# A change to a kernel

A Trainium2 kernel in Tile. Each change is traced through the code before it is run; then its result is given, and at the end why.

## The inputs

From the reference program:

~~~python
D_MODEL = 1024
BATCH = 1
SEQ = 256
DEPTH = 2
MLA_HEADS = 8
QK_NOPE_DIM = 64
QK_ROPE_DIM = 32
V_HEAD_DIM = 64
QK_HEAD_DIM = QK_NOPE_DIM + QK_ROPE_DIM
Q_LORA_RANK = D_MODEL // 4
KV_LORA_RANK = D_MODEL // 8
ROPE_BASE = 10000.0
Q_BLOCK = 128
LRU_WIDTH = D_MODEL // 2
LRU_HEADS = 8
LRU_HEAD_DIM = LRU_WIDTH // LRU_HEADS
CONV_WIDTH = 4
LRU_C = 8.0
IN_SPLITS = (Q_LORA_RANK, KV_LORA_RANK, QK_ROPE_DIM, LRU_WIDTH, LRU_WIDTH, D_MODEL, D_MODEL)
D_IN = sum(IN_SPLITS)
D_FF = 11 * D_MODEL // 4
N_EXPERTS = 8
TOP_K = 2
D_FF_EXPERT = 7 * D_MODEL // 2
MOE_BLOCK = 256
N_DENSE = (DEPTH + 1) // 2
N_MOE = DEPTH // 2
RMS_EPS = 1e-6
kernel_name = 'hybrid_mla_rglru_moe_block'
~~~

The reference program's inputs, by name, type and shape:

~~~text
x: float32 [1, 256, 1024]
positions: int32 [1, 256]
norm1_g: float32 [2, 1024]
w_in: float32 [2, 1024, 3488]
q_norm_g: float32 [2, 256]
w_uq: float32 [2, 256, 768]
kv_norm_g: float32 [2, 128]
w_ukv: float32 [2, 128, 1024]
qk_q_g: float32 [2, 96]
qk_k_g: float32 [2, 96]
w_up_attn: float32 [2, 512, 1024]
conv_w: float32 [2, 4, 512]
conv_b: float32 [2, 512]
w_rg: float32 [2, 8, 64, 64]
b_rg: float32 [2, 512]
w_ig: float32 [2, 8, 64, 64]
b_ig: float32 [2, 512]
lru_lambda: float32 [2, 512]
w_up_lru: float32 [2, 512, 1024]
w_o: float32 [2, 1024, 1024]
norm2_g: float32 [2, 1024]
ffn_w_gate: float32 [1, 1024, 2816]
ffn_w_up: float32 [1, 1024, 2816]
ffn_w_down: float32 [1, 2816, 1024]
moe_router: float32 [1, 1024, 8]
moe_w_gate: float32 [1, 8, 1024, 3584]
moe_w_up: float32 [1, 8, 1024, 3584]
moe_w_down: float32 [1, 8, 3584, 1024]
~~~

## The kernel

This version passes the check below. Parts that the changes do not touch are left out, as marked.

~~~python
import math
from contextlib import ExitStack
import concourse.bass as bass
import concourse.tile as tile
from concourse import mybir
from concourse.bass import ds
from concourse._compat import with_exitstack
from concourse.masks import make_identity
F32 = mybir.dt.float32
F32R = mybir.dt.float32r
BF16 = mybir.dt.bfloat16
I32 = mybir.dt.int32
U32 = mybir.dt.uint32
AF = mybir.ActivationFunctionType
OP = mybir.AluOpType
AX = mybir.AxisListType
PSUM = bass.MemoryType.PSUM
EPS = 1e-6
D, S, H = 1024, 256, 8
DB = D // 128
NOPE, ROPE, VD = 64, 32, 64
QD = NOPE + ROPE
QR, KVR = 256, 128
LW = 512
FF = 2816
# ... lines 26 to 32 stand in the diff
def f32(ap):
    return ap.bitcast(F32)
@with_exitstack
def trunk_kernel(ctx: ExitStack, tc: tile.TileContext, x, positions, norm1_g, w_in, q_norm_g, w_uq,
                 kv_norm_g, w_ukv, qk_q_g, qk_k_g, w_up_attn, conv_w, conv_b, w_rg, b_rg, w_ig, b_ig,
                 lru_lambda, w_up_lru, w_o, norm2_g, ffn_w_gate, ffn_w_up, ffn_w_down, moe_router,
                 moe_w_gate, moe_w_up, moe_w_down, out):
    nc = tc.nc
    V, A, PE, G, SP = nc.vector, nc.scalar, nc.tensor, nc.gpsimd, nc.sync
    DIN = w_in.shape[2]
    def pool(name, side=None, bufs=1, space=None):
        kw = dict(name=name, bufs=bufs, reuse_waits="tile")
# ... lines 45 to 50 left out
    psum = pool("psum", space=PSUM)
    hl = pool("hl", "left")
    rawA = pool("rawA", "left")
    raw_pools = [rawA]
    n_raw = [0]
    def bank(tag="mm", shape=(128, 512), name="bk"):
        t = psum.tile([128, 512], F32, name=name, tag=tag, bufs=4)
        return t
    def raw_tile(cols=4096):
        n_raw[0] += 1
        if len(raw_pools) > 1 and n_raw[0] % (NRAW_A + NRAW_B) >= NRAW_A:
            return raw_pools[1].tile([128, 4096], F32, name="raw", tag="rawB", bufs=NRAW_B)
        return rawA.tile([128, 4096], F32, name="raw", tag="rawA", bufs=NRAW_A)
    def load(src, offset, row, rows_of, cols):
        t = raw_tile()
# ... lines 66 to 72 stand in the diff
        lo = hl.tile([128, 1024], F32R, name="wl", tag="wl", bufs=NPIECE)
# ... lines 74 to 80 stand in the diff
        V.tensor_sub(lo, src, f32(hi))
    def mm3(o, l, r, start, stop, **kw):
        PE.matmul(o, l[0], r[0], start=start, stop=False, **kw)
        PE.matmul(o, l[0], r[1], start=False, stop=False, **kw)
        PE.matmul(o, l[1], r[0], start=False, stop=stop, **kw)
    xin = pool("xin", "right")
# ... lines 87 to 122 stand in the diff
        for i, ap in enumerate((qk_q_g, qk_k_g)):
            G.dma_start(grope[:, i], dram(ap, NOPE, [[0, 128], [QD, 2], [1, ROPE]]))
        pos_i = consts.tile([128, 2], I32, name="pos_i")
        G.dma_start(pos_i, dram(positions, 0, [[1, 128], [128, 2]]))
        import numpy as np
        inv = (np.float32(10000.0) ** (-np.arange(0, ROPE, 2, dtype=np.float32) / np.float32(ROPE))).astype(np.float32)
        invt = consts.tile([128, 16], F32, name="invt")
        for j in range(16):
            G.memset(invt[:, j:j + 1], float(inv[j]))
        pos_f = consts.tile([128, 2], F32, name="pos_f")
        V.tensor_copy(pos_f, pos_i)
        ang = consts.tile([128, 2, 2, 16], F32, name="ang")
        kk = consts.tile([128, 2, 2, 16], F32, name="kk")
        for t in range(2):
            for c in range(2):
                V.tensor_scalar(ang[:, t, c], invt, pos_f[:, t:t + 1], None, op0=OP.mult)
                V.tensor_scalar(kk[:, t, c], ang[:, t, c], 1.0 / (2 * math.pi), 0.25 if c == 0 else 0.0,
                                op0=OP.mult, op1=OP.add)
        V.tensor_scalar(kk, kk, 12582912.0, None, op0=OP.add)
        V.tensor_scalar(kk, kk, 12582912.0, None, op0=OP.subtract)
# ... lines 143 to 146 left out
        for c in (c1, c2, c3):
            V.scalar_tensor_tensor(ang, kk, -c, ang, op0=OP.mult, op1=OP.add)
        for t in range(2):
            V.tensor_scalar(ang[:, t, 0], ang[:, t, 0], math.pi / 2, None, op0=OP.add)
        V.tensor_scalar(ang, ang, 3.1415925, -3.1415925, op0=OP.min, op1=OP.max)
        cs = consts.tile([128, 2, 2, 16], F32, name="cs")
        A.activation(cs, ang, AF.Sin)
        for l in range(2):
            for i in range(2):
                rt = consts.tile([128, 2, 2, 2, 16], F32, name=f"rtab{l}{i}")
                for t in range(2):
                    g = grope[:, i, l].rearrange("p (h j) -> p h j", h=2)
                    V.tensor_tensor(rt[:, t], cs[:, t][:, :, None, :].to_broadcast([128, 2, 2, 16]),
                                    g[:, None].to_broadcast([128, 2, 2, 16]), op=OP.mult)
                cst["rtab", l, i] = rt
        gqk = consts.tile([128, 2], F32, name="gqk")
        V.memset(gqk, 1.0)
        V.tensor_mul(gqk[:NOPE], col("qg", 0, 2)[:NOPE], col("kg", 0, 2)[:NOPE])
        cmask = consts.tile([128, 128], F32, name="cmask")
        G.memset(cmask, 0.0)
        G.affine_select(out=cmask, in_=cmask, compare_op=OP.is_ge, fill=NEG, base=0, pattern=[[-1, 128]],
                        channel_multiplier=1)
        zr = consts.tile([128, 128], F32R, name="zr")
# ... lines 170 to 176 stand in the diff
        V.tensor_scalar(den, ex, 2.0, None, op0=OP.add)
        V.reciprocal(den, den)
        sv = consts.tile([128, 8], F32, name="sv")
        V.tensor_mul(sv, ex, den)
        s2 = consts.tile([128, 8], F32, name="s2")
        V.tensor_mul(s2, sv, sv)
        hr = consts.tile([128, 8], F32, name="hr")
        V.memset(hr, 2.0 / 17)
        for k in range(7, -1, -1):
            V.tensor_mul(hr, hr, s2)
            V.tensor_scalar(hr, hr, 2.0 / (2 * k + 1), None, op0=OP.add)
        V.tensor_mul(hr, hr, sv)
        nz = consts.tile([128, 8], F32, name="nz")
        V.tensor_scalar(nz, lam, -1.0, 0.0, op0=OP.mult, op1=OP.max)
        V.tensor_add(hr, hr, nz)
        lc = consts.tile([128, 3, 8], F32, name="lc")
        V.tensor_scalar(lc[:, 0], hr, -8.0, None, op0=OP.mult)
        V.tensor_scalar(lc[:, 1], hr, 8.0, None, op0=OP.mult)
        V.tensor_scalar(lc[:, 2], hr, -16.0, None, op0=OP.mult)
        cst.update(gqk=gqk, cmask=cmask, zr=zr, lc=lc)
    def rsqrt(pl, m, n, name):
        g = pl.tile([128, n], I32, name="rg_i", tag=f"rg_i{name}")
        y = f32(g)
        a = pl.tile([128, n], F32, name="rg_a", tag=f"rg_a{name}")
        V.tensor_scalar(g, m.bitcast(I32), 1, None, op0=OP.logical_shift_right)
        V.tensor_scalar(g, g, -1.0, float(0x5f3759df), op0=OP.mult, op1=OP.add)
        for k in range(3):
            G.tensor_mul(a, m, y)
            G.tensor_mul(a, a, y)
            G.tensor_scalar(a, a, -0.5, 1.5, op0=OP.mult, op1=OP.add)
            G.tensor_mul(m if k == 2 else y, y, a)
    class Norm:
        def __init__(self, pl, gname, l, bcast=True):
            self.g, self.l, self.pl, self.bcast = gname, l, pl, bcast
            self.h = (pl.tile([128, DB, S], F32R, name="hh", tag="hh"), pl.tile([128, DB, S], F32R, name="hlo", tag="hlo"))
            self.acc = pl.tile([128, S], F32, name="nacc", tag="nacc")
        def block(self, j):
            g = col(self.g, self.l * DB + j)
# ... lines 215 to 221 stand in the diff
            ps = bank(tag)
# ... lines 223 to 229 stand in the diff
                for t in range(2):
                    PE.transpose(pb[:, t * 128:(t + 1) * 128], self.rs[:, t:t + 1].to_broadcast([128, 128]), ident)
                self.rb = self.pl.tile([128, S], F32, name="rb", tag="rb")
                V.tensor_copy(self.rb, pb[:, :S])
    norm_pool = pool("norm", "left")
    def load_small(tile_, src, offset, row, rows_of, cols, eng=None):
        (eng or SP).dma_start(tile_, dram(src, offset, [[row, 128], [128 * row, rows_of], [1, cols]]))
    def mixer(l, norm, norm_out):
        mb = pool(f"mixB{l}", "left")
# ... lines 239 to 253 stand in the diff
                    mm3(a[:, :S], (ph[:, j], pl[:, j]), (hh[:, j], lo[:, j]), j == 0, j == DB - 1)
            if pair[0] == 0:
                norm.scales()
                rb = norm.rb
            for c, a in zip(pair, accs):
                if c == 288:
                    krT = ma.tile([128, S], F32, name="krT", tag="csq", bufs=3)
                    V.tensor_mul(krT, a[:, :S], rb)
                    continue
                b = c // 128
                V.tensor_mul(cq[:, b], a[:, :S], rb)
                sq = ma.tile([128, S], F32, name="csq", tag="csq", bufs=3)
                A.activation(sq, cq[:, b], AF.Square, scale=1.0 / 16 if b < 2 else 1.0)
                A.activation(cq[:, b], cq[:, b], AF.Copy, scale=col("qn", 2 * l + b) if b < 2 else col("kvn", l))
# ... lines 268 to 273 stand in the diff
        bd = []
        for w in (w_rg, w_ig):
            b = ma.tile([128, 4, 128], F32, name="bd", tag="bd", bufs=2)
            G.memset(b, 0.0)
            for s in range(2):
# ... lines 279 to 310 stand in the diff
            s4 = src.rearrange("p n (h j) -> p n h j", h=2)
            V.tensor_tensor(ra, s4, tab[:, None, 0].to_broadcast([128, n, 2, 16]), op=OP.mult)
# ... lines 313 to 343 stand in the diff
            ms = ma.tile([128, H], F32, name="msk", tag="msk", bufs=2)
# ... lines 345 to 445 stand in the diff
            for k in range(2):
                b = 2 * hb + k
                cw = [col("cw", l * 16 + i * 4 + b) for i in range(4)]
                V.tensor_scalar(xc[:, k], xl[:, b], cw[3], col("cb", l * 4 + b), op0=OP.mult, op1=OP.add)
                for i in range(3):
# ... lines 451 to 491 stand in the diff
        ml = mc.tile([128, DB, S], F32R, name="ml")
        if l == 1:
            raw_pools.append(pool("rawB", "right"))
        wb = load(w_up_lru, l * LW * D, D, 4, D)
        wa = load(w_up_attn, l * LW * D, D, 4, D)
        for j2 in range(4):
            c = slice(j2 * 256, (j2 + 1) * 256)
            bh, bl = split(wb[:, :, c])
            ah, al = split(wa[:, :, c])
            for jj in range(2):
                j = j2 * 2 + jj
                q = slice(jj * 128, (jj + 1) * 128)
                pb = bank()
                for k in range(4):
                    mm3(pb[:, :S], (bh[:, k, q], bl[:, k, q]), (yh[:, k], yl[:, k]), k == 0, k == 3)
                pa = bank()
                for k in range(4):
                    mm3(pa[:, :S], (ah[:, k, q], al[:, k, q]), (oh[:, k], ol[:, k]), k == 0, k == 3)
                V.tensor_mul(sgb[:, j], pb[:, :S], sgb[:, j])
                V.tensor_mul(sga[:, j], pa[:, :S], sga[:, j])
                V.tensor_add(sga[:, j], sga[:, j], sgb[:, j])
                split_act(mh[:, j], ml[:, j], sga[:, j])
        for n in range(2):
            w = load(w_o, l * D * D + n * CH, D, DB, CH)
            for b in range(4):
                ph, pl = split(w[:, :, b * 128:(b + 1) * 128])
                a = bank()
                for j in range(DB):
                    mm3(a[:, :S], (ph[:, j], pl[:, j]), (mh[:, j], ml[:, j]), j == 0, j == DB - 1)
                V.tensor_add(xT[:, n * 4 + b], xT[:, n * 4 + b], a[:, :S])
                norm_out.block(n * 4 + b)
        mc.release()
        mb.release()
    def ffn(l, norm, norm_out):
        fp = pool(f"ffn{l}", "left")
        base = (l // 2) * D * FF
        hh, lo = norm.h
        zr = cst["zr"]
        ya = [bank("at") for _ in range(4)]
        for k in range(4):
            PE.matmul(ya[k], zr, hh[:, 0:2].rearrange("p a b -> p (a b)"), start=True, stop=False,
                      skip_group_check=True)
        chunks = [(f0, min(CH, FF - f0)) for f0 in range(0, FF, CH)]
        def down(f0, n, ah, al):
            nb = n // 128
            w = load(ffn_w_down, base + f0 * D, D, nb, D)
            last = f0 + n == FF
            for k in range(4):
                ph, pl = split(w[:, :, k * 256:(k + 1) * 256])
                for jj in range(2):
                    q = slice(jj * 128, (jj + 1) * 128)
                    for f in range(nb):
                        mm3(ya[k][:, jj * S:(jj + 1) * S], (ph[:, f, q], pl[:, f, q]), (ah[:, f], al[:, f]), False,
                            last and jj == 1 and f == nb - 1, skip_group_check=True)
                if last:
                    for jj in range(2):
                        j = 2 * k + jj
                        V.tensor_add(xT[:, j], xT[:, j], ya[k][:, jj * S:(jj + 1) * S])
                        norm_out.block(j)
        prev = None
        for f0, n in chunks:
            wg = load(ffn_w_gate, base + f0, FF, DB, n)
            wu = load(ffn_w_up, base + f0, FF, DB, n)
            ah = fp.tile([128, 4, S], F32R, name="ah", tag="ah", bufs=2)
            al = fp.tile([128, 4, S], F32R, name="al", tag="al", bufs=2)
            for b in range(n // 128):
                ps = []
                for w in (wg, wu):
                    ph, pl = split(w[:, :, b * 128:(b + 1) * 128])
                    a = bank()
                    for j in range(DB):
                        mm3(a[:, :S], (ph[:, j], pl[:, j]), (hh[:, j], lo[:, j]), j == 0, j == DB - 1)
                    ps.append(a)
# ... lines 565 to 568 left out
                V.tensor_mul(s, ps[0][:, :S], norm.rb)
                V.tensor_mul(u, ps[1][:, :S], norm.rb)
                A.activation(s, s, AF.Silu)
                V.tensor_mul(s, s, u)
                split_act(ah[:, b], al[:, b], s)
# ... lines 574 to 577 left out
        fp.release()
    def moe(l, norm):
        i = l // 2
        mp = pool("moe", "left")
        g_bc = mp.tile([128, D], F32, name="g_bc", tag="ys")
# ... lines 583 to 586 left out
        G.iota(iota, pattern=[[1, 128]], base=0, channel_multiplier=0, allow_small_or_imprecise_dtypes=True)
        tri = mp.tile([128, 128], F32, name="tri")
        G.memset(tri, 1.0)
        G.affine_select(out=tri, in_=tri, compare_op=OP.is_gt, fill=0.0, base=0, pattern=[[1, 128]],
                        channel_multiplier=-1)
        hh, lo = norm.h
# ... lines 593 to 606 left out
        for j0 in range(0, DB, 4):
            for t in range(2):
                pt = bank("at")
# ... lines 610 to 635 left out
        pp = bank("at")
# ... lines 637 to 651 left out
        V.tensor_reduce(dsum, dl, axis=AX.X, op=OP.add)
# ... lines 653 to 693 left out
        def half(w_, e, f0, xgh, xgl):
            w = load(w_, GU + e * D * FE + f0, FE, DB, CH)
            a = bank()
            for j0 in range(0, DB, 2):
                ph, pl = split(w[:, j0:j0 + 2])
# ... lines 699 to 702 left out
        def turn(s, P=None):
            pt = bank("at")
# ... lines 705 to 715 left out
        def down(e, f0, ah, al, y):
            w = load(moe_w_down, DN + e * FE * D + f0 * D, D, 4, D)
            for b in range(4):
                ph, pl = split(w[:, b:b + 1])
# ... lines 720 to 723 left out
        def combine(y, CT):
# ... lines 725 to 727 left out
            for t in range(2):
                for n in range(2):
                    c = slice(n * 512, (n + 1) * 512)
                    po = bank("at")
                    PE.matmul(po, CT[:, t], ys[:, c], start=True, stop=True)
                    V.tensor_add(xk[:, t, c], xk[:, t, c], po)
        def overflow():
            longest = nc.values_load(cnt_i[0:1, 0:1], min_val=0, max_val=S)
            en = mp.tile([128, 1], F32, name="en")
            with tc.If(longest > 128):
                V.memset(en, 0.0)
                with tc.For_i(0, NE, 1) as e:
# ... lines 740 to 749 left out
                    for t in range(2):
                        V.tensor_scalar(P[:, t], iota, pe[:, 0, t:t + 1], None, op0=OP.is_equal)
                        V.tensor_scalar(C[:, t], iota, pe[:, 0, t:t + 1], pe[:, 1, t:t + 1], op0=OP.is_equal,
                                        op1=OP.mult)
                    xg = mp.tile([128, DB, 128], F32, name="xgo", tag="xg2")
                    for j0 in range(0, DB, 4):
                        pg = bank("at")
                        gather(pg, j0, P)
                        V.tensor_copy(xg[:, j0:j0 + 4], pg.rearrange("p (j s) -> p j s", j=4))
                    pc = bank("at")
                    for t in range(2):
                        PE.transpose(pc[:, t * 128:(t + 1) * 128], C[:, t], ident)
                    CT = mp.tile([128, 2, 128], F32, name="CT2", tag="CT", bufs=2)
                    V.tensor_copy(CT, pc[:, :256].rearrange("p (t q) -> p t q", t=2))
                    y = [bank("at") for _ in range(2)]
                    for f0 in chunks:
                        ps = []
                        for w_ in (moe_w_gate, moe_w_up):
                            w = raw_tile().rearrange("p (a b) -> p a b", a=DB)
                            SP.dma_start(w, w_[i, ds(e, 1), :, f0:f0 + CH].rearrange("o (a p) f -> p (o a) f", p=128))
                            a = bank()
                            for j in range(DB):
                                PE.matmul(a, xg[:, j], w[:, j], start=j == 0, stop=j == DB - 1)
                            ps.append(a)
                        s = mp.tile([128, CH], F32, name="s2", tag="s", bufs=3)
                        A.activation(s, ps[0], AF.Silu)
                        V.tensor_mul(s, s, ps[1])
                        pt = bank("at")
                        for b in range(4):
                            PE.transpose(pt[:, b * 128:(b + 1) * 128], s[:, b * 128:(b + 1) * 128], ident)
                        at = mp.tile([128, 4, 128], F32, name="at2", tag="ah", bufs=2)
                        V.tensor_copy(at, pt.rearrange("p (b q) -> p b q", b=4))
                        w = raw_tile().rearrange("p (a b) -> p a b", a=4)
                        SP.dma_start(w, moe_w_down[i, ds(e, 1), f0:f0 + CH].rearrange("o (a p) f -> p (o a) f", p=128))
                        for b in range(4):
                            for n in range(2):
                                PE.matmul(y[n], at[:, b], w[:, b, n * 512:(n + 1) * 512],
                                          start=f0 == 0 and b == 0, stop=f0 + CH == FE and b == 3)
                    combine(y, CT)
                    V.tensor_scalar(en, en, 1.0, None, op0=OP.add)
        def first_chunk():
            ps = []
            for w_ in (moe_w_gate, moe_w_up):
                w = load(w_, GU, FE, DB, CH)
                a = [bank() for _ in range(2)]
                for j0 in range(0, DB, 2):
                    ph, pl = split(w[:, j0:j0 + 2])
                    for t in range(2):
                        ts = slice(t * 128, (t + 1) * 128)
                        for j in range(2):
                            jj = j0 + j
                            mm3(a[t], (hh[:, jj, ts], lo[:, jj, ts]), (ph[:, j], pl[:, j]), jj == 0, jj == DB - 1)
                ps.append(a)
            acts = []
            for t in range(2):
                s = mp.tile([128, CH], F32, name="s", tag="s", bufs=3)
                A.activation(s, ps[0][t], AF.Silu, scale=ss[:, t:t + 1])
                V.scalar_tensor_tensor(s, ps[1][t], ss[:, t:t + 1], s, op0=OP.mult, op1=OP.mult)
                acts.append(s)
# ... lines 809 to 817 left out
        def finish(pe, pf, a):
            nonlocal y
            if pf == 0:
                y = [bank("at") for _ in range(2)]
            down(pe, pf, *a, y)
            if pf + CH == FE:
                combine(y, xg[pe][2])
        y = None
        for e, f0 in steps:
            xgh, xgl, _ = xg[e]
# ... lines 828 to 830 left out
            s = mp.tile([128, CH], F32, name="s", tag="s", bufs=3)
            A.activation(s, pg, AF.Silu)
            V.tensor_mul(s, s, pu)
            finish(prev[0], prev[1], a)
            prev = (e, f0, s)
            if f0 == 3 * CH and e + 1 < NE:
                xg.append(dispatch(e + 1))
        finish(prev[0], prev[1], turn(prev[2]))
        overflow()
        for t in range(2):
            SP.dma_start(dram(out, t * 128 * D, [[D, 128], [1, D]]), xk[:, t])
        raw_pools.pop().release()
        mp.release()
# ... lines 844 to 849 stand in the diff
    ffn(0, n1, n2)
    n3 = Norm(norm_pool, "n2", 1, bcast=False)
    mixer(1, n2, n3)
    moe(1, n3)
    norm_pool.release()
    rawA.release()
    hl.release()
    psum.release()
    consts.release()
_INS = ['x', 'positions', 'norm1_g', 'w_in', 'q_norm_g', 'w_uq', 'kv_norm_g', 'w_ukv', 'qk_q_g', 'qk_k_g',
        'w_up_attn', 'conv_w', 'conv_b', 'w_rg', 'b_rg', 'w_ig', 'b_ig', 'lru_lambda', 'w_up_lru', 'w_o',
        'norm2_g', 'ffn_w_gate', 'ffn_w_up', 'ffn_w_down', 'moe_router', 'moe_w_gate', 'moe_w_up',
        'moe_w_down']
_OUTS = [((1, 256, 1024), 'float32')]
def kernel(**inputs):
# ... lines 865 to 871 left out
    for name in _INS:
        a = _np.ascontiguousarray(inputs[name])
        arrays[f"in_{name}_dram"] = a
        args.append(nc.dram_tensor(f"in_{name}_dram", a.shape, _mybir.dt.from_np(a.dtype), kind="ExternalInput").ap())
    for i, (shape, dtype) in enumerate(_OUTS):
        dt = _mybir.dt.from_np(_np.dtype(dtype))
        args.append(nc.dram_tensor(f"out_{i}_dram", shape, dt, kind="ExternalOutput").ap())
# ... lines 879 to 882 left out
~~~

## The check

Each version is built for the chip and then run in the instruction-level simulator with its race detector on. The run must end, and the outputs must be finite and agree with the reference within bounds. A version can fail by a data race, a semaphore race, a deadlock, NaN or inf, wrong values, a read of memory that it has not written, or a refusal by the build. The simulator fills memory that was never written with NaN and refuses most reads of bytes that still belong to an earlier tile. Tile gives a tile its slot at its first write; tiles of one tag take their slots in the order in which the code first writes them, while other ready work may be reordered; a deadlock over slots is found when the kernel is built.

## Change 1, to the kernel above

~~~diff
--- before.py
+++ after.py
@@ -26,7 +26,9 @@
 NE, FE = 8, 3584
 CH = 512
 NRAW_A, NRAW_B, NPIECE = 2, 3, 4
-MIX_PRI = 1
+AHEAD, POOL_MIX = 3, 3
+START = (("inner", 0), ("k0", 0), ("q0", 1), ("k1", 2), ("q1", 3), ("l0", 4), ("l1", 6), ("a00", 7), ("a01", 8),
+         ("a10", 9), ("a11", 10), ("a12", 11), ("a13", 12), ("y0", 13), ("y1", 15))
 NEG = -1.0e30
 def dram(ap, offset, pattern):
     return bass.AP(tensor=ap.tensor, offset=ap.offset + offset, ap=pattern)
@@ -66,7 +68,8 @@
         v = t[:, :rows_of * cols].rearrange("p (a b) -> p a b", a=rows_of)
         SP.dma_start(v, dram(src, offset, [[row, 128], [128 * row, rows_of], [1, cols]]))
         return v
-    def split(view, out=None):
+    n_split = [0]
+    def split(view, pool_every=0):
         a, b = view.shape[1], view.shape[2]
         assert a * b <= 1024
         hi = hl.tile([128, 1024], F32R, name="wh", tag="wh", bufs=NPIECE)
@@ -74,7 +77,9 @@
         hv = hi[:, :a * b].rearrange("p (a b) -> p a b", a=a)
         lv = lo[:, :a * b].rearrange("p (a b) -> p a b", a=a)
         A.activation(hv, view, AF.Copy)
-        V.tensor_sub(lv, view, f32(hv))
+        n_split[0] += 1
+        eng = G if pool_every and n_split[0] % pool_every == 0 else V
+        eng.tensor_sub(lv, view, f32(hv))
         return hv, lv
     def split_act(hi, lo, src):
         A.activation(hi, src, AF.Copy)
@@ -87,36 +92,37 @@
     xt = xin.tile([128, 2, D], F32, name="xt")
     for t in range(2):
         SP.dma_start(xt[:, t, :], dram(x, t * 128 * D, [[D, 128], [1, D]]))
-    rows = xin.tile([128, 128], F32, name="rows")
-    V.memset(rows, 0.0)
     ident = consts.tile([128, 128], F32, name="ident")
     make_identity(nc, ident)
     ones = consts.tile([128, 128], F32, name="ones")
     V.memset(ones, 1.0)
     R0 = {}
-    r = 0
-    for name, ap, n, w in (("n1", norm1_g, 16, 128), ("n2", norm2_g, 16, 128), ("qn", q_norm_g, 4, 128),
-                           ("kvn", kv_norm_g, 2, 128), ("cb", conv_b, 8, 128), ("br", b_rg, 8, 128),
-                           ("bi", b_ig, 8, 128), ("lam", lru_lambda, 8, 128), ("cw", conv_w, 32, 128),
-                           ("qg", qk_q_g, 2, QD), ("kg", qk_k_g, 2, QD)):
-        R0[name] = r
-        A.dma_start(rows[r:r + n, :w], dram(ap, 0, [[w, n], [1, w]]))
-        r += n
     par = consts.tile([128, 128], F32, name="par")
+    def param_rows(entries, eng):
+        rows = f32(hl.tile([128, 1024], F32R, name="rows", tag="wh", bufs=NPIECE))[:, :128]
+        V.memset(rows, 0.0)
+        r = r0 = len(R0) * 16
+        for name, ap, n, w in entries:
+            R0[name] = r
+            eng.dma_start(rows[r:r + n, :w], dram(ap, 0, [[w, n], [1, w]]))
+            r += n
+        pp = bank("at")
+        PE.transpose(pp[:, :128], rows, ident)
+        A.activation(par[:, r0:r], pp[:, r0:r], AF.Copy)
     def col(name, i, n=1):
         return par[:, R0[name] + i:R0[name] + i + n]
-    pp = bank("at")
-    PE.transpose(pp[:, :128], rows, ident)
-    V.tensor_copy(par, pp[:, :128])
+    param_rows((("n1", norm1_g, 16, 128),), A)
     xT = consts.tile([128, DB, S], F32, name="xT")
-    for j0 in range(0, DB, 2):
-        pt = bank("at")
-        for j in range(2):
-            for t in range(2):
-                PE.transpose(pt[:, j * S + t * 128:j * S + (t + 1) * 128],
-                             xt[:, t, (j0 + j) * 128:(j0 + j + 1) * 128], ident)
-        V.tensor_copy(xT[:, j0:j0 + 2], pt.rearrange("p (j q) -> p j q", j=2))
-    xin.release()
+    for t in range(2):
+        for j0 in range(0, DB, 4):
+            pt = bank("at")
+            for j in range(4):
+                PE.transpose(pt[:, j * 128:(j + 1) * 128], xt[:, t, (j0 + j) * 128:(j0 + j + 1) * 128], ident)
+            V.tensor_copy(xT[:, j0:j0 + 4, t * 128:(t + 1) * 128], pt.rearrange("p (j q) -> p j q", j=4))
+    def more_parameters():
+        param_rows((("n2", norm2_g, 16, 128), ("qn", q_norm_g, 4, 128), ("kvn", kv_norm_g, 2, 128),
+                    ("cb", conv_b, 8, 128), ("br", b_rg, 8, 128), ("bi", b_ig, 8, 128), ("lam", lru_lambda, 8, 128),
+                    ("cw", conv_w, 32, 128), ("qg", qk_q_g, 2, QD), ("kg", qk_k_g, 2, QD)), A)
     cst = {}
     def late_constants():
         grope = consts.tile([128, 2, 2, ROPE], F32, name="grope")
@@ -170,7 +176,7 @@
         V.memset(f32(zr), 0.0)
         lam = col("lam", 0, 8)
         ab = consts.tile([128, 8], F32, name="ab")
-        A.activation(ab, lam, AF.Abs)
+        V.scalar_tensor_tensor(ab, lam, -1.0, lam, op0=OP.mult, op1=OP.max)
         ex = consts.tile([128, 8], F32, name="ex")
         A.activation(ex, ab, AF.Exp, scale=-1.0)
         den = consts.tile([128, 8], F32, name="den")
@@ -215,7 +221,7 @@
             A.activation(self.h[0][:, j], xT[:, j], AF.Copy, scale=g)
             V.scalar_tensor_tensor(self.h[1][:, j], xT[:, j], g, f32(self.h[0][:, j]), op0=OP.mult, op1=OP.subtract)
             sq = self.pl.tile([128, S], F32, name="nsq", tag="nsq", bufs=2) if j else self.acc
-            A.activation(sq, xT[:, j], AF.Square, scale=D ** -0.5)
+            G.tensor_mul(sq, xT[:, j], xT[:, j])
             if j:
                 G.tensor_add(self.acc, self.acc, sq)
         def scales(self, tag="at"):
@@ -223,7 +229,7 @@
             for t in range(2):
                 PE.matmul(ps[:, t:t + 1], self.acc[:, t * 128:(t + 1) * 128], ones[:, :1], start=True, stop=True)
             self.rs = self.pl.tile([128, 2], F32, name="rs", tag="rs")
-            V.tensor_scalar(self.rs, ps[:, :2], EPS, None, op0=OP.add)
+            V.tensor_scalar(self.rs, ps[:, :2], 1.0 / D, EPS, op0=OP.mult, op1=OP.add)
             rsqrt(self.pl, self.rs, 2, "n")
             if self.bcast:
                 pb = bank(tag)
@@ -239,15 +245,20 @@
         ma = pool(f"mixA{l}", "right")
         wbase = l * D * DIN
         hh, lo = norm.h
-        t0 = load(w_in, wbase, DIN, DB, 416)
+        t0 = raw_tile()
+        t0a = t0[:, :2048].rearrange("p (a b) -> p a b", a=DB)
+        t0b = t0[:, 2048:3328].rearrange("p (a b) -> p a b", a=DB)
+        SP.dma_start(t0a, dram(w_in, wbase, [[DIN, 128], [128 * DIN, DB], [1, 256]]))
+        SP.dma_start(t0b, dram(w_in, wbase + 256, [[DIN, 128], [128 * DIN, DB], [1, 160]]))
+        if not cst:
+            more_parameters()
         wuq = ma.tile([128, 2, H * QD], F32, name="wuq")
-        load_small(wuq, w_uq, l * QR * H * QD, H * QD, 2, H * QD)
         wukv = ma.tile([128, 1, D], F32, name="wukv")
-        load_small(wukv, w_ukv, l * KVR * D, D, 1, D)
         cq = ma.tile([128, 3, S], F32, name="cq")
         sqs = []
         for pair in ((0, 128), (256, 288)):
-            pcs = [split(t0[:, :, c:c + 128]) for c in pair]
+            src = t0a if pair[0] == 0 else t0b
+            pcs = [split(src[:, :, c - pair[0]:c - pair[0] + 128]) for c in pair]
             accs = [bank() for _ in pair]
             for j in range(DB):
                 for (ph, pl), a in zip(pcs, accs):
@@ -268,6 +279,8 @@
                 sqs.append(sq)
                 if b == 1:
                     G.tensor_add(sqs[0], sqs[0], sqs[1])
+        load_small(wuq, w_uq, l * QR * H * QD, H * QD, 2, H * QD)
+        load_small(wukv, w_ukv, l * KVR * D, D, 1, D)
         if not cst:
             late_constants()
         lc, gqk, cmask = cst["lc"], cst["gqk"], cst["cmask"]
@@ -279,32 +292,6 @@
                 G.dma_start(b[64 * s:64 * s + 64, :, 64 * s:64 * s + 64],
                             dram(w, (l * 8 + s) * 64 * 64, [[64, 64], [2 * 64 * 64, 4], [1, 64]]))
             bd.append(b)
-        st = bank("at")
-        for t in range(2):
-            PE.matmul(st[:, 2 + t:3 + t], sqs[2][:, t * 128:(t + 1) * 128], ones[:, :1], start=True, stop=True)
-            PE.matmul(st[:, t:t + 1], sqs[0][:, t * 128:(t + 1) * 128], ones[:, :1], start=True, stop=True)
-        mc2 = ma.tile([128, 2, 2], F32, name="mc2")
-        mcf = mc2.rearrange("p a t -> p (a t)")
-        V.tensor_scalar(mcf[:, :2], st[:, :2], EPS, None, op0=OP.add)
-        V.tensor_scalar(mcf[:, 2:], st[:, 2:4], 1.0 / KVR, EPS, op0=OP.mult, op1=OP.add)
-        skv = ma.tile([128, 2], F32, name="skv")
-        V.tensor_copy(skv, mcf[:, 2:])
-        rsqrt(ma, skv, 2, "s")
-        pk = bank("at")
-        for t in range(2):
-            PE.transpose(pk[:, t * 128:(t + 1) * 128], krT[:, t * 128:(t + 1) * 128], ident)
-        kr = pk[:, :256].rearrange("p (t c) -> p t c", t=2)[:, :, 96:]
-        krs = ma.tile([128, 2, ROPE], F32, name="krs")
-        V.tensor_copy(krs, kr)
-        krq = ma.tile([128, 2], F32, name="krq")
-        krj = ma.tile([128, ROPE], F32, name="krj")
-        for t in range(2):
-            A.activation(krj, krs[:, t], AF.Square, scale=QD ** -0.5, accum_out=krq[:, t:t + 1])
-        kc = ma.tile([128, 2, 2], F32, name="kc")
-        V.tensor_scalar(kc[:, 0], mc2[:, 0], EPS, None, op0=OP.mult)
-        V.scalar_tensor_tensor(kc[:, 1], krq, EPS, mc2[:, 1], op0=OP.add, op1=OP.mult)
-        rtk = ma.tile([128, 2], F32, name="rtk")
-        V.tensor_mul(rtk, mc2[:, 1], skv)
         def rope(dst, src, tab, n):
             ra = ma.tile([128, n, 2, 16], F32, name="ra", tag=f"ra{n}")
             rb = ma.tile([128, n, 2, 16], F32, name="rb", tag=f"rb{n}")
@@ -313,31 +300,50 @@
             V.tensor_tensor(rb, s4, tab[:, None, 1].to_broadcast([128, n, 2, 16]), op=OP.mult)
             V.tensor_sub(dst[:, :, :16], ra[:, :, 0], rb[:, :, 1])
             V.tensor_add(dst[:, :, 16:], ra[:, :, 1], rb[:, :, 0])
+        mc2 = ma.tile([128, 2, 2], F32, name="mc2")
+        skv = ma.tile([128, 2], F32, name="skv")
+        krs = ma.tile([128, 2, ROPE], F32, name="krs")
         krr = ma.tile([128, 2, ROPE], F32, name="krr")
-        for t in range(2):
-            rope(krr[:, t:t + 1], krs[:, t:t + 1], cst["rtab", l, 1][:, t], 1)
+        kc = ma.tile([128, 2, 2], F32, name="kc")
+        rtk = ma.tile([128, 2], F32, name="rtk")
+        vt = ma.tile([128, 2, H, VD], F32, name="vt")
+        qT = ma.tile([128, H, S], F32, name="qT")
+        kT = ma.tile([128, H, S], F32, name="kT")
+        fq = ma.tile([128, 2, H], F32, name="fq")
+        sums = ma.tile([128, 2, H], F32, name="sums")
         xl = ma.tile([128, 4, S], F32, name="xl")
         gel = ma.tile([128, 4, S], F32, name="gel")
         sga = mb.tile([128, DB, S], F32, name="sga")
         sgb = mb.tile([128, DB, S], F32, name="sgb")
-        def proj_chunk(i, dst, fn, pri):
-            w = load(w_in, wbase + 416 + CH * i, DIN, DB, CH)
-            for b in range(4):
-                with tc.high_priority(pri):
-                    ph, pl = split(w[:, :, b * 128:(b + 1) * 128])
-                a = bank()
-                for j in range(DB):
-                    mm3(a[:, :S], (ph[:, j], pl[:, j]), (hh[:, j], lo[:, j]), j == 0, j == DB - 1)
-                with tc.high_priority(pri):
-                    V.tensor_mul(dst[:, b], a[:, :S], rb)
-            if fn:
-                A.activation(dst, dst, fn)
-        vt = ma.tile([128, 2, H, VD], F32, name="vt")
         oh = mb.tile([128, 4, S], F32R, name="oh")
         ol = mb.tile([128, 4, S], F32R, name="ol")
-        qT = ma.tile([128, H, S], F32, name="qT")
-        kT = ma.tile([128, H, S], F32, name="kT")
-        fq = ma.tile([128, 2, H], F32, name="fq")
+        yh = mb.tile([128, 4, S], F32R, name="yh")
+        yl = mb.tile([128, 4, S], F32R, name="yl")
+        def inner():
+            st = bank("at")
+            for t in range(2):
+                PE.matmul(st[:, 2 + t:3 + t], sqs[2][:, t * 128:(t + 1) * 128], ones[:, :1], start=True, stop=True)
+                PE.matmul(st[:, t:t + 1], sqs[0][:, t * 128:(t + 1) * 128], ones[:, :1], start=True, stop=True)
+            mcf = mc2.rearrange("p a t -> p (a t)")
+            V.tensor_scalar(mcf[:, :2], st[:, :2], EPS, None, op0=OP.add)
+            V.tensor_scalar(mcf[:, 2:], st[:, 2:4], 1.0 / KVR, EPS, op0=OP.mult, op1=OP.add)
+            pk = bank("at")
+            for t in range(2):
+                PE.transpose(pk[:, t * 128:(t + 1) * 128], krT[:, t * 128:(t + 1) * 128], ident)
+            V.tensor_copy(krs, pk[:, :256].rearrange("p (t c) -> p t c", t=2)[:, :, 96:])
+            yield
+            krq = ma.tile([128, 2], F32, name="krq")
+            krj = ma.tile([128, ROPE], F32, name="krj")
+            for t in range(2):
+                A.activation(krj, krs[:, t], AF.Square, scale=QD ** -0.5, accum_out=krq[:, t:t + 1])
+            V.tensor_copy(skv, mcf[:, 2:])
+            rsqrt(ma, skv, 2, "s")
+            V.tensor_scalar(kc[:, 0], mc2[:, 0], EPS, None, op0=OP.mult)
+            V.scalar_tensor_tensor(kc[:, 1], krq, EPS, mc2[:, 1], op0=OP.add, op1=OP.mult)
+            yield
+            for t in range(2):
+                rope(krr[:, t:t + 1], krs[:, t:t + 1], cst["rtab", l, 1][:, t], 1)
+            V.tensor_mul(rtk, mc2[:, 1], skv)
         def keys(t):
             ts = slice(t * 128, (t + 1) * 128)
             pv = [bank("at") for _ in range(2)]
@@ -345,101 +351,110 @@
             for n in range(2):
                 PE.matmul(pv[n], cq[:, 2, ts], wukv[:, 0, n * 512:(n + 1) * 512], start=True, stop=True)
             v4 = [p.rearrange("p (h d) -> p h d", h=4) for p in pv]
+            yield
             for n in range(2):
                 sk = ma.tile([128, 4, NOPE], F32, name="sk", tag="sq", bufs=1)
                 A.activation(sk, v4[n][:, :, :NOPE], AF.Square, scale=QD ** -0.5)
                 V.tensor_reduce(ms[:, 4 * n:4 * n + 4], sk, axis=AX.X, op=OP.add)
             V.tensor_scalar(ms, ms, kc[:, 1, t:t + 1], None, op0=OP.add)
             rsqrt(ma, ms, H, "k")
+            yield
+            for n in range(2):
+                A.activation(vt[:, t, 4 * n:4 * n + 4], v4[n][:, :, NOPE:], AF.Copy, scale=skv[:, t:t + 1])
+            yield
             rr = ma.tile([128, H], F32, name="rr", tag="rr", bufs=2)
             V.tensor_scalar(rr, ms, rtk[:, t:t + 1], None, op0=OP.mult)
             kn = ma.tile([128, H, QD], F32, name="kn", tag="kn")
             for n in range(2):
                 hs = slice(4 * n, 4 * n + 4)
-                A.activation(vt[:, t, hs], v4[n][:, :, NOPE:], AF.Copy, scale=skv[:, t:t + 1])
                 V.tensor_tensor(kn[:, hs, :NOPE], v4[n][:, :, :NOPE],
                                 ms[:, hs, None].to_broadcast([128, 4, NOPE]), op=OP.mult)
             V.tensor_tensor(kn[:, :, NOPE:], krr[:, t:t + 1].to_broadcast([128, H, ROPE]),
                             rr[:, :, None].to_broadcast([128, H, ROPE]), op=OP.mult)
+            yield
             for n in range(2):
                 pb = bank("at")
                 for h in range(4):
                     PE.transpose(pb[:QD, h * 128:(h + 1) * 128], kn[:, 4 * n + h], ident)
-                V.tensor_copy(kT[:QD, 4 * n:4 * n + 4, ts], pb[:QD].rearrange("p (h q) -> p h q", h=4))
+                A.activation(kT[:QD, 4 * n:4 * n + 4, ts], pb[:QD].rearrange("p (h q) -> p h q", h=4), AF.Copy)
         def queries(t):
             ts = slice(t * 128, (t + 1) * 128)
             qn = ma.tile([128, H, QD], F32, name="qn", tag="qn")
             ms = fq[:, t]
+            q4 = []
             for n in range(2):
-                hs = slice(4 * n, 4 * n + 4)
                 pq = bank("at")
                 for c in range(2):
                     PE.matmul(pq[:, :384], cq[:, c, ts], wuq[:, c, n * 384:(n + 1) * 384], start=c == 0, stop=c == 1)
-                q4 = pq[:, :384].rearrange("p (h d) -> p h d", h=4)
-                A.activation(qn[:, hs, :NOPE], q4[:, :, :NOPE], AF.Copy)
-                rope(qn[:, hs, NOPE:], q4[:, :, NOPE:], cst["rtab", l, 0][:, t], 4)
+                q4.append(pq[:, :384].rearrange("p (h d) -> p h d", h=4))
+            yield
+            for n in range(2):
+                hs = slice(4 * n, 4 * n + 4)
+                A.activation(qn[:, hs, :NOPE], q4[n][:, :, :NOPE], AF.Copy)
+                rope(qn[:, hs, NOPE:], q4[n][:, :, NOPE:], cst["rtab", l, 0][:, t], 4)
+            yield
+            for n in range(2):
                 sq = ma.tile([128, 4, QD], F32, name="sq", tag="sq", bufs=1)
-                A.activation(sq, q4, AF.Square, scale=QD ** -0.5)
-                V.tensor_reduce(ms[:, hs], sq, axis=AX.X, op=OP.add)
+                A.activation(sq, q4[n], AF.Square, scale=QD ** -0.5)
+                V.tensor_reduce(ms[:, 4 * n:4 * n + 4], sq, axis=AX.X, op=OP.add)
+            V.tensor_scalar(ms, ms, kc[:, 0, t:t + 1], None, op0=OP.add)
+            rsqrt(ma, ms, H, "q")
+            yield
+            for n in range(2):
                 pa = bank("at")
                 for h in range(4):
                     PE.transpose(pa[:QD, h * 128:(h + 1) * 128], qn[:, 4 * n + h], ident)
-                A.activation(qT[:QD, hs, ts], pa[:QD].rearrange("p (h q) -> p h q", h=4), AF.Copy,
+                A.activation(qT[:QD, 4 * n:4 * n + 4, ts], pa[:QD].rearrange("p (h q) -> p h q", h=4), AF.Copy,
                              scale=gqk[:QD, l:l + 1])
-            V.tensor_scalar(ms, ms, kc[:, 0, t:t + 1], None, op0=OP.add)
-            rsqrt(ma, ms, H, "q")
             V.tensor_scalar(ms, ms, QD ** -0.5, None, op0=OP.mult)
-        sums = ma.tile([128, 2, H], F32, name="sums")
-        def softmax(ps, t, h0, n, nk):
+        def attend(t, h0):
+            nk, n = 128 * (t + 1), 4 if t == 0 else 2
             hs = slice(h0, h0 + n)
+            ps = bank("at").rearrange("p (h k) -> p h k", h=n)
+            for i in range(n):
+                PE.matmul(ps[:, i], qT[:QD, h0 + i, t * 128:(t + 1) * 128], kT[:QD, h0 + i, :nk], start=True, stop=True)
+            yield
             V.tensor_tensor(ps[:, :, nk - 128:], ps[:, :, nk - 128:],
                             cmask[:, None, :].to_broadcast([128, n, 128]), op=OP.add)
             mx = ma.tile([128, 4], F32, name="mx", tag="mx", bufs=3)
             V.tensor_reduce(mx[:, :n], ps, axis=AX.X, op=OP.max, negate=True)
             V.tensor_mul(mx[:, :n], mx[:, :n], fq[:, t, hs])
+            yield
             p = ma.tile([128, n, nk], F32, name="p", tag="p", bufs=2)
             for h in range(n):
                 A.activation(p[:, h], ps[:, h], AF.Exp, bias=mx[:, h:h + 1], scale=fq[:, t, h0 + h:h0 + h + 1],
                              accum_out=sums[:, t, h0 + h:h0 + h + 1])
-            return p
-        def attend(t, n):
-            nk, per = 128 * (t + 1), 4 if t == 0 else 2
+            yield
+            pT = bank("at")
+            pf = p.rearrange("p h k -> p (h k)")
+            for b in range(4):
+                PE.transpose(pT[:, b * 128:(b + 1) * 128], pf[:, b * 128:(b + 1) * 128], ident)
+            pTs = ma.tile([128, 4, 128], F32, name="pTs", tag="pTs", bufs=2)
+            A.activation(pTs, pT.rearrange("p (b q) -> p b q", b=4), AF.Copy)
+            yield
             po = bank("at")
-            for g in range(4 // per):
-                ps = bank("at")
-                psv = ps.rearrange("p (h k) -> p h k", h=per)
-                h0 = 4 * n + g * per
-                for i in range(per):
-                    PE.matmul(psv[:, i], qT[:QD, h0 + i, t * 128:(t + 1) * 128], kT[:QD, h0 + i, :nk],
-                              start=True, stop=True)
-                p = softmax(psv, t, h0, per, nk)
-                pT = bank("at")
-                pf = p.rearrange("p h k -> p (h k)")
-                for b in range(4):
-                    PE.transpose(pT[:, b * 128:(b + 1) * 128], pf[:, b * 128:(b + 1) * 128], ident)
-                pTs = ma.tile([128, 4, 128], F32, name="pTs", tag="pTs", bufs=2)
-                A.activation(pTs, pT.rearrange("p (b q) -> p b q", b=4), AF.Copy)
-                for i in range(per):
-                    h = g * per + i
-                    for kb in range(t + 1):
-                        PE.matmul(po[:, h * VD:(h + 1) * VD], pTs[:, i * (t + 1) + kb],
-                                  vt[:, kb, h0 + i], start=kb == 0, stop=kb == t)
+            for i in range(n):
+                for kb in range(t + 1):
+                    PE.matmul(po[:, i * VD:(i + 1) * VD], pTs[:, i * (t + 1) + kb], vt[:, kb, h0 + i],
+                              start=kb == 0, stop=kb == t)
+            yield
             ri = ma.tile([128, 4], F32, name="ri", tag="ri", bufs=2)
-            V.reciprocal(ri, sums[:, t, 4 * n:4 * n + 4])
+            V.reciprocal(ri[:, :n], sums[:, t, hs])
             on = ma.tile([128, 256], F32, name="on", tag="on", bufs=1)
-            V.tensor_tensor(on.rearrange("p (h d) -> p h d", h=4),
-                            po[:, :256].rearrange("p (h d) -> p h d", h=4),
-                            ri[:, :, None].to_broadcast([128, 4, VD]), op=OP.mult)
+            V.tensor_tensor(on[:, :n * VD].rearrange("p (h d) -> p h d", h=n),
+                            po[:, :n * VD].rearrange("p (h d) -> p h d", h=n),
+                            ri[:, :n, None].to_broadcast([128, n, VD]), op=OP.mult)
+            yield
             pt = bank("at")
-            for b in range(2):
+            nb = n // 2
+            for b in range(nb):
                 PE.transpose(pt[:, b * 128:(b + 1) * 128], on[:, b * 128:(b + 1) * 128], ident)
-            split_act(oh[:, 2 * n:2 * n + 2, t * 128:(t + 1) * 128],
-                      ol[:, 2 * n:2 * n + 2, t * 128:(t + 1) * 128],
-                      pt[:, :256].rearrange("p (b q) -> p b q", b=2))
-        yh = mb.tile([128, 4, S], F32R, name="yh")
-        yl = mb.tile([128, 4, S], F32R, name="yl")
+            split_act(oh[:, h0 // 2:h0 // 2 + nb, t * 128:(t + 1) * 128],
+                      ol[:, h0 // 2:h0 // 2 + nb, t * 128:(t + 1) * 128],
+                      pt[:, :nb * 128].rearrange("p (b q) -> p b q", b=nb))
+        hs_ = {}
         def lru(hb):
-            xc = ma.tile([128, 2, S], F32, name="xc", tag="xc", bufs=2)
+            xc = hs_[hb] = ma.tile([128, 2, S], F32, name="xc", tag="xc", bufs=2)
             rg = ma.tile([128, 2, S], F32, name="rg", tag="rg", bufs=1)
             ig = ma.tile([128, 2, S], F32, name="ig", tag="ig", bufs=1)
             th = ma.tile([128, 2, S], F32, name="th", tag="th", bufs=1)
@@ -451,41 +466,74 @@
                     s = 3 - i
                     V.scalar_tensor_tensor(xc[:, k, s:], xl[:, b, :S - s], cw[i], xc[:, k, s:],
                                            op0=OP.mult, op1=OP.add)
+                yield
                 for i, (g, bias) in enumerate(((rg, "br"), (ig, "bi"))):
                     pg = bank()
                     PE.matmul(pg[:, :S], bd[i][:, b], xc[:, k], start=True, stop=True)
                     A.activation(g[:, k], pg[:, :S], AF.Sigmoid, bias=col(bias, l * 4 + b))
+            yield
             x2 = xl[:, 2 * hb:2 * hb + 2]
             for k in range(2):
                 i = l * 4 + 2 * hb + k
                 A.activation(th[:, k], rg[:, k], AF.Tanh, scale=lc[:, 1, i:i + 1])
                 A.activation(x2[:, k], rg[:, k], AF.Exp, scale=lc[:, 2, i:i + 1])
                 A.activation(rg[:, k], rg[:, k], AF.Exp, scale=lc[:, 0, i:i + 1])
+            yield
             V.scalar_tensor_tensor(th, x2, 1.0, th, op0=OP.add, op1=OP.mult)
+            V.tensor_mul(ig, ig, xc)
+            yield
             A.activation(th, th, AF.Sqrt)
-            V.tensor_mul(ig, ig, xc)
+            yield
             V.tensor_mul(th, th, ig)
             for k in range(2):
                 V.tensor_tensor_scan(xc[:, k], rg[:, k], th[:, k], 0.0, op0=OP.mult, op1=OP.add)
-            return xc
-        PRI = MIX_PRI
-        proj_chunk(0, xl, None, 1)
-        for t in range(2):
-            keys(t)
-            queries(t)
-        for t in range(2):
-            for n in range(2):
-                attend(t, n)
-        hs = [lru(hb) for hb in range(2)]
-        proj_chunk(1, gel, AF.Gelu_apprx_tanh, PRI)
-        for hb in range(2):
+        def lru_out(hb):
             g2 = gel[:, 2 * hb:2 * hb + 2]
-            V.tensor_mul(g2, g2, hs[hb])
+            V.tensor_mul(g2, g2, hs_[hb])
             split_act(yh[:, 2 * hb:2 * hb + 2], yl[:, 2 * hb:2 * hb + 2], g2)
-        for i in range(2):
-            proj_chunk(2 + i, sga[:, 4 * i:4 * i + 4], AF.Sigmoid, PRI)
-        for i in range(2):
-            proj_chunk(4 + i, sgb[:, 4 * i:4 * i + 4], AF.Sigmoid, PRI)
+            yield
+        starts = START
+        make = dict(inner=lambda: inner(), k0=lambda: keys(0), k1=lambda: keys(1), q0=lambda: queries(0),
+                    q1=lambda: queries(1), a00=lambda: attend(0, 0), a01=lambda: attend(0, 4),
+                    a10=lambda: attend(1, 0), a11=lambda: attend(1, 2), a12=lambda: attend(1, 4),
+                    a13=lambda: attend(1, 6), l0=lambda: lru(0), l1=lambda: lru(1), y0=lambda: lru_out(0),
+                    y1=lambda: lru_out(1))
+        active = []
+        def step(slot):
+            for k, v in starts:
+                if v == slot:
+                    active.append(make[k]())
+            for g in list(active):
+                if next(g, "end") == "end":
+                    active.remove(g)
+        blocks = [(i, b) for i in range(6) for b in range(4)]
+        ws, pcs = {}, {}
+        def prepare(k):
+            i, b = blocks[k]
+            if b == 0:
+                ws[i] = load(w_in, wbase + 416 + CH * i, DIN, DB, CH)
+            pcs[k] = split(ws[i][:, :, b * 128:(b + 1) * 128], POOL_MIX)
+        for k in range(AHEAD):
+            prepare(k)
+        for k, (i, b) in enumerate(blocks):
+            if k + AHEAD < len(blocks):
+                prepare(k + AHEAD)
+            ph, pl = pcs[k]
+            a = bank()
+            for j in range(DB):
+                mm3(a[:, :S], (ph[:, j], pl[:, j]), (hh[:, j], lo[:, j]), j == 0, j == DB - 1)
+            dst = xl[:, b] if i == 0 else gel[:, b] if i == 1 else (sga if i < 4 else sgb)[:, (i % 2) * 4 + b]
+            V.tensor_mul(dst, a[:, :S], rb)
+            if i == 1 and b == 3:
+                A.activation(gel, gel, AF.Gelu_apprx_tanh)
+            step(k)
+        k = len(blocks)
+        while active or any(v >= k for _, v in starts):
+            step(k)
+            k += 1
+        for g in (sgb, sga):
+            for i in range(2):
+                A.activation(g[:, 4 * i:4 * i + 4], g[:, 4 * i:4 * i + 4], AF.Sigmoid)
         ma.release()
         mc = pool(f"mixC{l}", "left")
         mh = mc.tile([128, DB, S], F32R, name="mh")
@@ -844,6 +892,7 @@
     n0 = Norm(norm_pool, "n1", 0)
     for j in range(DB):
         n0.block(j)
+    xin.release()
     n1 = Norm(norm_pool, "n2", 0)
     mixer(0, n0, n1)
     n2 = Norm(norm_pool, "n1", 1)
~~~

### Trace

1. The hunks in order.
 - Constants: `MIX_PRI` goes; `AHEAD, POOL_MIX = 3, 3` and the slot table `START` come.
 - `split`: the low-part subtraction goes to GpSimd on each third call when `pool_every` is set; SBUF tags `wh`, `wl`, `NPIECE` = 4.
 - `param_rows`: staging in tag `wh`, one "at" bank, `par` filled in two parts. The x transposes are regrouped four blocks to a bank.
 - `ab`: a VectorE max replaces Abs.
 - `Norm`: the square moves to GpSimd; 1/D moves into `scales`.
 - Mixer head: `t0` by two DMAs, `more_parameters`, `load_small` moved down.
 - `inner`, `keys`, `queries`, `attend`, `lru`, `lru_out` become generators, run by `step` between projection blocks. Tags "at" (4 banks), `kn`, `qn`, `sq`, `p`, `pTs`, `on`, `xc`.
 - Sigmoids of `sga`, `sgb` go to the end; `xin.release()` moves below the `n0` blocks.

2. Parameters. First call: `len(R0) * 16` = 0, rows 0..15 and `par[:, 0:16]`. Second: `len(R0)` = 1, so r0 = 16, and 16+4+2+8+8+8+8+32+2+2 = 90 rows end at 106, within 128. `V.memset(rows, 0.0)` covers all of `rows[:, :128]` before the DMAs, so the 96-wide `qg` rows hold no NaN. Is any name read before its call? `n0.block` uses only "n1"; "qn" is first read in the pair loop, after `more_parameters()`; `late_constants` comes later. Closed.

3. `par` and `xT`. The transposes fill 4 × 128 = 512 columns of one bank, and the copy goes to `xT[:, j0:j0 + 4, t * 128:(t + 1) * 128]`; t in 0..1 and j0 in 0, 4 cover all of it. `ident` is made before both uses. Closed.

4. Norm. `G.tensor_mul(sq, xT[:, j], xT[:, j])` has SBUF operands only, so the Trainium skill's ban on GpSimd in PSUM is kept. At j = 0, `sq` is `self.acc`, so it is written before the first add. The sum is unscaled, and `1.0 / D, EPS` restores the mean. GpSimd's `tensor_sub` in `split` reads the raw tile and `hv`, both SBUF. |lam| as max(-lam, lam) is right. Closed.

5. `t0`. 8 × 256 = 2048 columns, then 8 × 160 = 1280 end at 3328 of 4096. Pair (256, 288) takes columns 0:128 and 32:160 of `t0b`. `krT` is still from column 288, with the rope part at 96..127. Closed.

6. The slot schedule. `step(slot)` appends the starts in table order, then advances each active generator once. Segments, counted by yields:
 - `inner`: three, at slots 0, 1, 2.
 - `keys`: four yields, five segments K1 (two `pv` banks), K2 (`sk`, `ms`), K3 (`vt`), K4 (`kn`), K5 (transposes to `pb`). k0: slots 0..4. k1: slots 2..6.
 - `queries`: three yields, four segments Q1 (two `pq` banks), Q2 (`qn`, rope), Q3 (`sq`), Q4 (transposes to `pa`). q0: slots 1..4. q1: slots 3..6.

7. Are cross-generator values written first? `kc[:, 1]` is read in k0's K2 at slot 1; `inner`, first in `active`, writes it in the same slot. `skv` is final at slot 1 and read at slot 2 (K3). `krr` and `rtk` are written at slot 2 and read at slot 3 (K4). `kc[:, 0]` is read at slot 3. All written earlier in code; closed.

8. Do the four "at" banks suffice? `bank` gives `bufs=4`. Each `pv` lives until K4, whose line is `V.tensor_tensor(kn[:, hs, :NOPE], v4[n][:, :, :NOPE], ...)`. Each `pq` lives until Q3, `A.activation(sq, q4[n], AF.Square, ...)`. First writes in code order:
 - slot 0: `st`, `pk` (both done within the segment), then pv0, pv0'.
 - slot 1: pq0, pq0'. Four held.
 - slot 2: pv1, pv1' (k1's K1). Nothing is free in code order.
 - slot 3: k0's K4 and q0's Q3 give up pv0 and pq0; q1's Q1 then writes pq1, pq1'.
 - slot 4: k0's K5 writes pb, pb'; q0's Q4 writes pa, pa'.

9. Is the shortage at slot 2 fatal? pv1 waits for a bank of pv0 or pq0. K4 of k0 needs `ms`, `rr`, `krr` and the first `kn` tile; Q2 and Q3 of q0 need the first `qn` and `sq`. None needs pv1. Other ready work may go ahead, so these reads run and free four banks. pv1, pv1', pq1, pq1' then take them. No cycle here.

10. Slot 4: what must finish before pb gets a bank? Tiles of one tag are first written in code order, so pb follows pv1, pv1', pq1 and pq1', and these four fill the tag. One of them has to be released.
 - pv1 and pv1' are released only after k1's K4 (slot 5), which writes k1's `kn`. That tile is `ma.tile([128, H, QD], F32, name="kn", tag="kn")` with no `bufs`, and `pool(name, side=None, bufs=1, ...)` makes it one slot. It holds k0's `kn`, whose last readers are the K5 transposes `PE.transpose(pb[:QD, ...], kn[:, 4 * n + h], ident)`. Those need pb.
 - pq1 and pq1' are read by q1's Q2, `A.activation(qn[:, hs, :NOPE], q4[n][:, :, :NOPE], AF.Copy)`. The `qn` tag has one slot too, held by q0's `qn` until q0's Q4 transposes it into pa and pa'. These come after pb in "at" order.

11. Can any bank escape? Each of pv1 and pv1' has its own `kn` read (n = 0, 1) into the same blocked tile. Each of pq1 and pq1' has its own `qn` write into the same blocked tile. K2 and K3 reads of pv1 and pv1' may run, but do not release them while the other reads remain. So pb → (pv1: kn slot → K5 → pb) and pb → (pq1: qn slot → Q4 → pa → after pb). All four exits close on pb: a cycle over slots, with no dependence on timing. Reordering does not help, since first writes within "at" keep code order and pq1 (slot 3) precedes pb (slot 4).

12. Was this possible before the change? There `keys(0)`, `queries(0)`, `keys(1)`, `queries(1)` ran one after another, so `kn` was transposed before the next `pv` was written. The cycle comes from the interleaving, through `("k1", 2)` and `("q1", 3)` in `START`.

13. Remaining places, briefly. `prepare` keeps up to 4 pieces in `wh`/`wl`: at block k, pieces k..k+3, with `NPIECE` = 4; at k = 0 piece 3 takes the last, and at k = 1 piece 4 follows the matmuls of piece 0. That fits. The six w_in chunks load in turn and free their raw slots after the splits. `l0` at slot 4 reads `xl[:, 0..1]` after chunk 0 (k = 3); `l1` at slot 6 reads `xl[:, 2..3]`, also ready. `y0` at slot 13 comes after the Gelu at k = 7 and after l0's seven segments (two in the k loop), slots 4..10; `y1` at slot 15 comes after l1's last at 12. No value fault is seen.

14. Weighing. Operands, writers and arithmetic traced here hold. The one fault is the slot cycle in mixer 0 among "at", `kn` and `qn`. It stands on every schedule that keeps the tag order, and is found at build, ahead of any simulated value. The left-out pool lines 45 to 50 could only matter if they altered `bufs`, and the printed default is 1. The forecast is a deadlock over slots.

Verdict before the run: it deadlocks (chance of passing: 6 in 100).

### Result

The version deadlocked.

~~~text
DeadlockException: Deadlock detected!
Tile qn_767 (needed by I-831, InstActivation from kernel.py::393) is waiting for a slot of tag 'qn' (without tag= or offset=, a tile's tag is its name) of pool 'mixA0' (bufs=1); all of that tag's slots are held by qn_614.
Tile kn_887 (needed by I-888, InstTensorTensor from kernel.py::370) is waiting for a slot of tag 'kn' (without tag= or offset=, a tile's tag is its name) of pool 'mixA0' (bufs=1); all of that tag's slots are held by kn_717.
Tile bk_804 (needed by I-805, InstMatmult from kernel.py::378) is waiting for a slot of tag 'at' of pool 'psum' (bufs=4); all of that tag's slots are held by bk_680, bk_681, bk_768, bk_771.
Tile raw_2028 (needed by I-2029, InstDMACopy from kernel.py::69) is waiting for a slot of tag 'rawA' of pool 'rawA' (bufs=2); all of that tag's slots are held by raw_1744, raw_1746.
Tile wh_1888 (needed by I-1890, InstActivation from kernel.py::79) is waiting for a slot of tag 'wh' (without tag= or offset=, a tile's tag is its name) of pool 'hl' (bufs=4); all of that tag's slots are held by wh_1748, wh_1752, wh_1818, wh_1822.
If the tiles on a line above must be live at the same time, raise bufs= for their tag or give some of them another tag.
  line 928, in kernel: with _tile.TileContext(nc) as tc:
~~~

## Trying a fix

Step 10 found it: `bk_804` is k0's `pb`; `bk_680`, `bk_681` (k1's `pv`) wait through `kn_887` for `kn_717`, `bk_768`, `bk_771` (q1's `pq`) through `qn_767` for `qn_614`. `START` must delay k1 and q1; l1 likewise enters l0's single `rg` slot early.

~~~diff
--- before.py
+++ after.py
@@ -28,5 +28,5 @@
 NRAW_A, NRAW_B, NPIECE = 2, 3, 4
 AHEAD, POOL_MIX = 3, 3
-START = (("inner", 0), ("k0", 0), ("q0", 1), ("k1", 2), ("q1", 3), ("l0", 4), ("l1", 6), ("a00", 7), ("a01", 8),
+START = (("inner", 0), ("k0", 0), ("q0", 1), ("k1", 3), ("q1", 4), ("l0", 4), ("l1", 9), ("a00", 7), ("a01", 8),
          ("a10", 9), ("a11", 10), ("a12", 11), ("a13", 12), ("y0", 13), ("y1", 15))
 NEG = -1.0e30
~~~

In code order, k1 now takes banks after k0 and q0 release theirs at slot 3; q1 makes four only after `pb` and `pa` are copied. Both finish at slot 7, before a00. The attends also peak at four. l1 writes `rg` at slot 10 after l0's last read and ends at 15, just before y1. Every printed tag then fits in code order. Left-out lines and a hidden value or race fault remain the risk. Chance of passing: 86 in 100.

The patched version passed the check.

The run confirms that the new starts let this build end with outputs in bounds; the patched version was not run on a chip. It cures the fault by giving up part of the overlap of k1 and q1 with k0 and q0. The try's "must delay k1 and q1" is stronger than the cycle asks: by count, q1 at slot 4 with k1 still at slot 2 would leave two of the four banks for `pb` and then `pa`, but that was not run. Moving l1 from slot 6 to slot 9 was not tested alone. The cause's "likewise" overstates it: l1 would wait for `rg`, but l0's last segments need no bank and nothing from l1, so that wait ends.

## Why change 1 failed

The deciding rule is that one tag's tiles are first written in code order, which the section on the check states. Other ready work may pass a blocked tile, but a later tile of the same tag may not. Before the change, `keys` and `queries` ran one after another, so each `kn` and `qn` was transposed before the next `keys` or `queries` call took banks.

On a chip. The build stops while the instructions are being ordered, so no program exists and nothing reaches a chip.

The trace in hindsight. Steps 8 to 11 decided it, and the message confirms their count of held banks and one-slot tiles.

The message's `bufs=1` for `kn` and `qn` settles the doubt over the left-out pool lines that step 14 names.

The failing build does not settle step 13's view of the later slots. By their numbers and order, the held `raw_1744`, `raw_1746` and the four held `wh` tiles in the message fit the loads and pieces of the up-projections. Those wait for the attention outputs, so these two lines follow from the cycle and do not speak against step 13's count of the `w_in` pieces. The patched version keeps the attend starts and the `prepare` order, and it passes. It moves l1, so it does not test the old `lru` order.

To carry over. When straight-line phases become interleaved generators, list the first writes of each shared tag slot by slot. Look for a point at which every held bank waits, directly or through other tiles, for a tile slot whose last reader needs a later bank of the same tag. One held bank that can still be released lets the next first write go on.
